# A change to a kernel

A Trainium2 kernel in raw Bass. Each change is traced through the code before it is run; then its result is given, and at the end why.

## The inputs

From the reference program:

~~~python
D_MODEL = 2048
BATCH = 1
SEQ = 256
DEPTH = 1
N_META = 16
GRID_W = 64
C_HY = 1024
HY_ORDER = 2
HY_EMB = 33
HY_HID = 64
SHORT_K = 3
C_FN = 1024
FN_GROUPS = 4
C_NA = 1024
NA_HEADS = 16
NA_HEAD_DIM = C_NA // NA_HEADS
NA_KH_MAX = 8
NA_KW = 16
NA_QB = 16
NA_KU = 32
N_BRANCH = 3
EPS = 1e-6
NEG_INF = -1e30
SPLIT_SIZES = ((HY_ORDER + 1) * C_HY, C_HY, C_FN, C_FN, 3 * C_NA, C_NA, N_BRANCH * D_MODEL)
N_IN = sum(SPLIT_SIZES)
kernel_name = 'hybrid_hyena_fnet_natten_encoder'
_drawn_inputs = setup_inputs
def setup_inputs(seed: int = 0) -> dict:
    key = jax.random.key(seed)
    ks = jax.random.split(key, 24)
    def nrm(k, shape, std):
        return std * jax.random.normal(k, shape, jnp.float32)
    L = SEQ + N_META
    decay0 = jnp.linspace(math.log(1e-2) / 1.5, math.log(1e-2) / 0.3, C_HY, dtype=jnp.float32)
    return {
        'x': nrm(ks[0], (BATCH, SEQ, D_MODEL), 1.0),
        'meta_tokens': nrm(ks[1], (N_META, D_MODEL), 1.0),
        'norm_g': 1.0 + nrm(ks[2], (DEPTH, D_MODEL), 0.02),
        'w_in': nrm(ks[3], (DEPTH, D_MODEL, N_IN), D_MODEL ** -0.5),
        'hy_conv_w': nrm(ks[4], (DEPTH, SHORT_K, (HY_ORDER + 1) * C_HY), SHORT_K ** -0.5),
        'hy_conv_b': nrm(ks[5], (DEPTH, (HY_ORDER + 1) * C_HY), 0.02),
        'hy_flt_w1': nrm(ks[6], (DEPTH, HY_EMB, HY_HID), HY_EMB ** -0.5),
        'hy_flt_b1': nrm(ks[7], (DEPTH, HY_HID), 0.1),
        'hy_flt_w2': nrm(ks[8], (DEPTH, HY_HID, HY_HID), HY_HID ** -0.5),
        'hy_flt_b2': nrm(ks[9], (DEPTH, HY_HID), 0.1),
        'hy_flt_w3': nrm(ks[10], (DEPTH, HY_HID, HY_HID), HY_HID ** -0.5),
        'hy_flt_b3': nrm(ks[11], (DEPTH, HY_HID), 0.1),
        'hy_flt_w4': nrm(ks[12], (DEPTH, HY_HID, HY_ORDER * 2 * C_HY), 0.5 * L ** -0.5),
        'hy_flt_freq': 1.0 + nrm(ks[13], (DEPTH, HY_HID), 0.1),
        'hy_decay': jnp.broadcast_to(decay0, (DEPTH, HY_ORDER, 2, C_HY)) + nrm(ks[14], (DEPTH, HY_ORDER, 2, C_HY), 0.1),
        'hy_skip': nrm(ks[15], (DEPTH, HY_ORDER, C_HY), 0.5),
        'na_rpb': nrm(ks[16], (DEPTH, NA_HEADS, 2 * NA_KH_MAX - 1, 2 * NA_KW - 1), 0.1),
        'na_meta_bias': nrm(ks[17], (DEPTH, NA_HEADS, N_META), 0.1),
        'w_branch_a': nrm(ks[18], (DEPTH, C_HY, D_MODEL), C_HY ** -0.5),
        'w_branch_b': nrm(ks[19], (DEPTH, C_FN, D_MODEL), C_FN ** -0.5),
        'w_branch_c': nrm(ks[20], (DEPTH, C_NA, D_MODEL), C_NA ** -0.5),
        'w_out': nrm(ks[21], (DEPTH, D_MODEL, D_MODEL), D_MODEL ** -0.5),
        'final_g': 1.0 + nrm(ks[22], (D_MODEL,), 0.02),
    }
def setup_inputs(seed=0):
    import zlib
    import numpy as np
    out = dict(_drawn_inputs(seed))
    spreads = {}
    factors = {'norm_g': 4.802,
     'hy_conv_b': 3.776,
     'na_rpb': 50.936,
     'na_meta_bias': 173.157,
     'final_g': 22.656}
    for name, (base, spread) in spreads.items():
        noise = np.random.default_rng([zlib.crc32(name.encode()), seed]).standard_normal(out[name].shape)
        drawn = base * np.exp(spread * noise) if base else spread * noise
        out[name] = jnp.asarray(drawn.astype(out[name].dtype))
    for name, factor in factors.items():
        out[name] = (out[name] * factor).astype(out[name].dtype)
    return out
~~~

## The kernel

This version passes the check below. Parts that the changes do not touch are left out, as marked.

~~~python
from contextlib import ExitStack
import math
import numpy as np
import concourse.bass as bass
from concourse import mybir
F32 = mybir.dt.float32
F32R = mybir.dt.float32r
ALU = mybir.AluOpType
ACT = mybir.ActivationFunctionType
D = 2048
L = 272
NM = 16
NG = L - NM
C = 1024
CC = 256
CH = C // CC
KT = D // 128
# ... lines 18 to 23 left out
HID, EMB = 64, 33
FFT_N = 2 * L
HL = L // 2
# ... lines 27 to 33 left out
WB = 2 * CC
# ... lines 35 to 38 left out
FK = CC // 2 + 1
# ... lines 40 to 48 left out
BLOCK_AT = {name: i for i, (name, _, _) in enumerate(BLOCKS)}
# ... lines 50 to 57 left out
    before = 2 + c * NBLK + BLOCK_AT[name] + 1
# ... lines 59 to 79 left out
def constants():
# ... lines 81 to 91 left out
    wide = [part[:, at:at + HL] for b in (2 * L, 3 * L) for part, at in ((hi, b), (lo, b), (hi, b + HL))]
    extra_bins = [part[:, at:at + NM] for part in (hi, lo) for at in (0, L)]
# ... lines 94 to 98 left out
    first, extra = slice(NM, NM + 128), slice(0, NM)
    te, to, tr = slice(NM, NM + 128), slice(NM + 128, L), slice(0, NM)
# ... lines 101 to 107 left out
    more = [part[:, 512 + 2 * NM * tt:512 + 2 * NM * tt + 2 * NM] for tt in range(2) for part in (hi, lo)]
# ... lines 109 to 130 left out
    for i, (p, n) in enumerate(TOK):
# ... lines 132 to 138 left out
def build(nc, x, meta, w_stream, filt_in, sym_in, fch_in, ftok_in, net_in, negt_in, mask_in, ident_in, params_in, w4,
# ... lines 140 to 151 left out
    stat = place("stat", [128, 16])
    raw_at = at[0]
    raw = place("raw", [128, 4, 8 * CC])
    at[0] = raw_at
    w_lo = place("w_lo", [128, 4, 2, 4 * CC], F32R)
    xn_at = at[0]
    xn_hi = place("xn_hi", [128, KT, L], F32R)
    xn_lo = place("xn_lo", [128, KT, L], F32R)
    w_hi = place("w_hi", [128, 2, 2, 4 * CC], F32R)
# ... lines 161 to 233 left out
    xin = place("xin", [128, 3, D])
    at[0] = attn_at
    net = place("net", [128, 3 * HID + 4 + L])
    mlpw, zt = net[:, 0:3 * HID + 4], net[0:EMB, 3 * HID + 4:]
# ... lines 238 to 241 left out
    m_hi = place("m_hi", [128, KT, NG], F32R)
    m_lo = place("m_lo", [128, KT, NG], F32R)
# ... lines 244 to 252 left out
    xg_hi = place("xg_hi", [128, KT, NG], F32R)
    at[0] = xn_at
    xg_lo = place("xg_lo", [128, KT, NG], F32R)
# ... lines 256 to 263 left out
    with ExitStack() as ctx:
        ps = ctx.enter_context(nc.psum_tensor("ps", [128, 8, 512], F32))
        def sem(name):
            return ctx.enter_context(nc.semaphore(name))
        w_landed = [sem(f"w_landed{i}") for i in range(4)]
        hi_done = sem("hi_done")
        lo_done = sem("lo_done")
        half_used = sem("half_used")
        out_mm = sem("out_mm")
        mt_mm = sem("mt_mm")
        x_landed = [sem(f"x_landed{i}") for i in range(3)]
# ... lines 275 to 280 stand in the diff
        mask_landed = sem("mask_landed")
        w4_landed = sem("w4_landed")
        dec_landed = sem("dec_landed")
        hid_hi = sem("hid_hi")
        hid_done = sem("hid_done")
        w4hi_done = sem("w4hi_done")
        w4lo_done = sem("w4lo_done")
        mlp_mm = sem("mlp_mm")
        mlp_red = sem("mlp_red")
        mlp_sin = sem("mlp_sin")
        x_sq = sem("x_sq")
# ... lines 292 to 364 left out
        f_std = sem("f_std")
        f_rstd = sem("f_rstd")
        f_done = sem("f_done")
        f1_done = sem("f1_done")
        out_written = sem("out_written")
        pool_link = sem("pool_link")
        zeroed = sem("zeroed")
        dve_link = sem("dve_link")
        block = ctx.enter_context(nc.Block())
# ... lines 374 to 386 stand in the diff
                sp.dma_start(raw[:, w % 4, :], w_stream[w]).then_inc(w_landed[w % 4], 16)
            sp.wait_ge(f_done, 1)
            sp.dma_start(out[0:128, :], hg[:, 0, :]).then_inc(out_written, 16)
            sp.wait_ge(f_done, 2)
            sp.dma_start(out[128:256, 0:D // 2], hg[:, 1, 0:D // 2]).then_inc(out_written, 16)
# ... lines 392 to 403 stand in the diff
                    pool.wait_ge(env_done, 3 * g)
                for rows in (slice(0, HID), slice(HID, 2 * HID)):
                    pool.dma_start(w4s[rows, :, :].rearrange("p d n -> p (d n)"), w4[g]).then_inc(w4_landed, 16)
                pool.dma_start(absd[:, :, :].rearrange("p d n -> p (d n)"),
                               decay[g].partition_broadcast(128)).then_inc(dec_landed, 16)
            for stacked in (sd_rest[0:STACK, :, :].rearrange("p d n -> p (d n)"), uT_hi[0:STACK, 2, :],
                            vT_rest[0:STACK, :], pT_rest[0:STACK, :]):
                nc.gpsimd.memset(stacked.bitcast(F32), 0.0).then_inc(zeroed, 1)
            def load_table(name, table, hi, lo, n):
                pool.dma_start(hi, table[:, 0:n]).then_inc(table_landed[name], 16)
                pool.dma_start(lo, table[:, n:]).then_inc(table_landed[name], 16)
            pool.wait_ge(x_landed[1], 16)
# ... lines 416 to 430 left out
            def make_bias(c):
                pool.wait_ge(b_landed, (c + 1) * 48)
                for hh in range(HC):
# ... lines 434 to 437 left out
                    nc.gpsimd.tensor_tensor(grid, toeplitz, msk, ALU.add)
# ... lines 439 to 445 left out
            pool.wait_ge(xt_mm, KT)
# ... lines 447 to 478 left out
        def pair_of():
# ... lines 480 to 483 left out
            return {kind: 2 * ((n + 1) % 4) for n, kind in enumerate(order)}, dict(zip(order[4:], order))
        PAIR, FORMER = pair_of()
        @block.tensor
        def _(pe):
# ... lines 488 to 494 left out
            def mlp_matmul(layer):
                if layer == 0:
                    pe.wait_ge(first_landed, 32)
                else:
                    pe.wait_ge(mlp_sin, layer)
                for part in range(2):
                    rows = slice(HID * part, HID * part + HID)
                    if layer == 0:
                        ins = mm(ps[rows, 3, 0:HL], mlpw[0:EMB, 0:HID], zt[:, HL * part:HL * part + HL], start=True, stop=True)
                    else:
                        ins = mm(ps[rows, 3, 0:HL], mlpw[rows, HID * layer:HID * layer + HID], hid[rows, :], start=True, stop=True)
                ins.then_inc(mlp_mm, 1)
            def turn_x(ks):
                for k in ks:
# ... lines 509 to 512 left out
                    for t, p in ((2, 0), (0, NM), (1, NM + 128)):
                        last = nc.tensor.transpose(ps[:, 4 + k % 4, p:p + 128], xin[:, t, 128 * k:128 * k + 128], ident[:, :])
# ... lines 515 to 561 left out
            def proj_half(w, bank, half, p0, nt):
                pe.wait_ge(lo_done, 2 * w + nt + 1)
                for k in range(8):
                    cols = slice(128 * k, 128 * k + 128)
                    last = three(ps[:, bank + nt, 0:L - p0], w_hi[:, w % 2, nt, cols], w_lo[:, w % 4, nt, cols],
                                 xn_hi[:, 8 * half + k, p0:L], xn_lo[:, 8 * half + k, p0:L], half == 0 and k == 0,
                                 half == 1 and k == 7)
                last.then_inc(half_used, 1)
            def proj_slab(w, bank, half, p0):
                for nt in range(2):
                    proj_half(w, bank, half, p0, nt)
            def first_slabs():
                for k in range(KT):
# ... lines 575 to 580 stand in the diff
                        last = three(ps[:, nt, 0:L], w_hi[:, w, nt, cols], w_lo[:, w, nt, cols], xn_hi[:, k, :], xn_lo[:, k, :],
                                     k == 0, k == KT - 1)
                        if kk == 7:
# ... lines 584 to 590 stand in the diff
                    for i in range(2):
                        dst = ps[:, bank, CC * t + 128 * i:CC * t + 128 * i + 128] if t < 2 else \
                            ps[0:n, bank + 1, 128 * i:128 * i + 128]
                        last = nc.tensor.transpose(dst, src[:, i, p:p + n], ident[:, :])
                last.then_inc(t_mm, 1)
            def forward(f, bank):
                fp, fn = TOK[f]
                for ri in range(2):
                    out_ap = ps[0:fn, bank, CC * ri:CC * ri + CC]
                    main, rest = L * ri + fp, (5 + ri) * L + fp
# ... lines 601 to 612 left out
            def inverse():
                for i in range(2):
                    chans = slice(128 * i, 128 * i + 128)
# ... lines 616 to 627 left out
            def scores(hh):
                for a in range(2):
                    ks = slice(NM, NM + L) if a == 0 else slice(0, L)
# ... lines 631 to 651 left out
            def fnet_channels(t, bank):
                p, n = TOK[t]
                cols = (slice(0, FK + 1), slice(FK - 1, 2 * FK), slice(0, 2 * FK))[t]
                for i in range(2):
                    last = three(ps[0:n, bank, cols], fi_hi[:, i, p:p + n], fi_lo[:, i, p:p + n], fch_hi[:, i, cols],
                                 fch_lo[:, i, cols], i == 0, i == 1)
# ... lines 658 to 668 left out
            def wide_slab(w, pair, a_hi, a_lo, k0, count, p0):
                for kh in range(2):
                    pe.wait_ge(lo_done, 2 * w + kh + 1)
                    for tt in range(2):
                        toks = slice(p0 + 128 * tt, p0 + 128 * tt + 128)
                        for kk in range(2):
                            k = k0 + 2 * kh + kk
                            cols = slice(WB * kk, WB * kk + WB)
                            last = three(ps[:, pair + tt, :], a_hi[:, k, toks], a_lo[:, k, toks], w_hi[:, w % 2, kh, cols],
                                         w_lo[:, w % 4, kh, cols], k == 0, k == count - 1)
                        if tt == 0 and w >= W3 and k == count - 1:
                            last.then_inc(out_mm, 1)
                    last.then_inc(half_used, 1)
            mlp_matmul(0)
            pe.wait_ge(ident_landed, 16)
            pe.wait_ge(meta_zeroed, 2)
            pe.wait_ge(meta_scaled, 1)
            pe.wait_ge(x_scaled, 1)
            pe.wait_ge(x1_scaled, 1)
# ... lines 688 to 697 stand in the diff
            pe.wait_ge(proj_read, 1)
            pe.wait_ge(table_landed["fch"], 32)
            fnet_channels(0, 4)
            fnet_channels(1, 5)
            for c in range(CH):
                for t in range(S1):
                    name, _, n = BLOCKS[t // 2]
                    if t % 2 == 0:
                        pe.wait_ge(proj_read, 1 + c * NBLK + t // 2 - (c == LAST and name == "fgate"))
                    if c == LAST and name in ("fin", "fgate"):
                        q = t - 14 if name == "fin" else t - 16
                        wide_slab(slab_of(c, t), PAIR["gate", 0, 0], xn_hi, xn_lo, 4 * q, KT, NM)
                    elif c == 0 and t == 0:
                        proj_half(EARLY, 0, 0, 0, 0)
                        pe.wait_ge(table_landed["filt"], 32)
                        filter_xy(0)
                        proj_half(EARLY, 0, 0, 0, 1)
# ... lines 715 to 837 left out
            for j in range(JW):
                for b in range(3):
# ... lines 840 to 842 left out
                    for q in range(4 if j or b else 0):
                        wide_slab(w, pair, xg_hi, xg_lo, 4 * q, KT, 0)
# ... lines 845 to 852 left out
            def last_slabs(pair):
                for tt in range(2):
                    toks = slice(128 * tt, 128 * tt + 128)
                    for q in (2, 3):
                        for kh in range(2):
                            if tt == 0:
                                pe.wait_ge(mlo_done, q + 1)
                                pe.wait_ge(lo_done, 2 * (NW - 4 + q) + kh + 1)
                            for kk in range(2):
                                k = 4 * q + 2 * kh + kk
                                cols = slice(WB * kk, WB * kk + WB)
                                last = three(ps[:, pair + tt, :], m_hi[:, k, toks], m_lo[:, k, toks],
                                             w_hi[:, q % 2, kh, cols], w_lo[:, q, kh, cols], False, k == KT - 1)
                    last.then_inc(out_mm, 1)
            for i in range(JW):
                pair = pair_free(("out", i))
                for q in range(4 if i < JW - 1 else 2):
                    pe.wait_ge(mlo_done, q + 1)
                    wide_slab(w, pair, m_hi, m_lo, 4 * q, KT, 0)
# ... lines 872 to 876 left out
        def _(act):
            A = nc.scalar.activation
            def split(w, part):
                act.wait_ge(w_landed[w % 4], (w // 4 + 1) * 16)
                if w > 1:
                    act.wait_ge(half_used, 2 * (w - 2) + part + 1)
                A(w_hi[:, w % 2, part, :], raw[:, w % 4, 1024 * part:1024 * part + 1024], ACT.Copy).then_inc(hi_done, 1)
            def split_both(w):
                for part in range(2):
                    split(w, part)
            def square(t):
                n = TOK[t][1]
                act.wait_ge(x_landed[t], 16)
                if t < 2:
                    act.wait_ge(x_sq, t + 1)
                A(ps[0:n, 4:8, :].rearrange("p a n -> p (a n)"), xin[0:n, t, :], ACT.Square,
                  accum_out=stat[0:n, t:t + 1]).then_inc(x_sq, 1)
            def deviation(t, squares_):
                n = TOK[t][1]
                act.wait_ge(x_sq, squares_)
                A(stat[0:n, 8 + t:9 + t], stat[0:n, t:t + 1], ACT.Sqrt, scale=1.0 / D, bias=stat[0:n, 11:12]).then_inc(x_std, 1)
            def sine(layer):
                act.wait_ge(mlp_red, layer + 1)
                A(hid[:, :], red[:, 0, :], ACT.Sin).then_inc(mlp_sin, 1)
            def turned_high(ks):
                for k in ks:
                    act.wait_ge(xt_mm, k + 1)
# ... lines 904 to 928 stand in the diff
            turned_high(range(14, KT))
            def weights4(g):
                act.wait_ge(w4_landed, 32 * g + 32)
                A(w4_hi[:, :, :], w4s[:, :, :], ACT.Copy).then_inc(w4hi_done, 1)
                act.wait_ge(dec_landed, 16 * g + 16)
                A(absd[:, :, :], absd[:, :, :], ACT.Abs).then_inc(dec_abs, 1)
                act.wait_ge(dec_abs, g + 1)
            weights4(0)
            sine(2)
            act.wait_ge(mlp_sin, 3)
            for part in range(2):
                ins = A(hid_s[0:HID, HL * part:HL * part + HL], hid[HID * part:HID * part + HID, :], ACT.Copy)
# ... lines 941 to 947 left out
            def sd_high(g, tt):
                n = TOK[tt][1]
                act.wait_ge(sd_done, 3 * g + tt + 1)
                if tt < 2:
                    ins = A(sd_hi[:, tt, :, :], sd[:, :, :], ACT.Copy)
                else:
                    A(sd_rest[0:n, :, :], sd[0:n, :, :], ACT.Copy)
                    ins = A(sd_rest[32:32 + n, :, :], sd[0:n, :, :], ACT.Copy)
                ins.then_inc(sdhi_done, 1)
            def keep_x(g):
# ... lines 958 to 961 left out
                A(kspec[:, o_, 0, :, :].rearrange("p r n -> p (r n)"), ps[:, 7, :], ACT.Copy).then_inc(kx_evac, 1)
            def keep_f(g):
# ... lines 964 to 966 left out
                A(kspec[0:NM, g % 2, 2, :, :].rearrange("p r n -> p (r n)"), ps[2 * NM:3 * NM, 7, :],
                  ACT.Copy).then_inc(kf_half, 1)
# ... lines 969 to 1004 left out
            def evac(c, name, b):
# ... lines 1006 to 1017 left out
                elif name == "q":
                    for hh in range(HC):
                        r = slice(64 * (hh % 2), 64 * (hh % 2) + 64)
                        ins = A(q_two[r, hh, :].rearrange("p (r n) -> p r n", r=4),
                                ps[r, bank + hh // 2, 0:NG].rearrange("p (r n) -> p r n", r=4)[:, :, ::-1], ACT.Copy, scale=0.125)
                elif name == "k":
                    act.wait_ge(yb_done, c + 1)
                    for odd in range(2):
                        for rows in (0, 64):
                            ins = A(k_hi[rows:rows + 64, odd:HC:2, 0:L], ps[64 * odd:64 * odd + 64, bank:bank + 2, 0:L], ACT.Copy)
                    ins.then_inc(khi_done, 1)
                    act.wait_ge(khi_done, c + 1)
                    ins = A(k_hi[:, :, L:L + NM], k_hi[:, :, 0:NM].bitcast(F32), ACT.Copy)
                elif name == "fin":
                    act.wait_ge(fi_done, c + 2)
                    A(fi_hi[:, :, :], fi[:, :, :], ACT.Copy).then_inc(fihi_done, 1)
# ... lines 1034 to 1042 left out
            def turned(n_th, done, dst, rest, bank, ready, w=CC, twin=32):
                act.wait_ge(ready, n_th)
                A(dst, ps[:, bank, :].rearrange("p (t n) -> p t n", t=2), ACT.Copy)
                A(rest[0:NM], ps[0:NM, bank + 1, 0:w], ACT.Copy)
                A(rest[twin:twin + NM], ps[0:NM, bank + 1, 0:w], ACT.Copy).then_inc(done, 1)
            def turned_values(c):
                act.wait_ge(t_mm, c * 3 + 2)
                A(v_two[:, :, 0:64], ps[:, 4, :].rearrange("p (b n) -> p b n", n=64), ACT.Copy)
                A(vT_rest[0:NM], ps[0:NM, 5, 0:CC], ACT.Copy)
                A(vT_rest[32:32 + NM], ps[0:NM, 5, 0:CC], ACT.Copy).then_inc(t_hi, 1)
            def attended(c, hh):
                r = slice(64 * (hh % 2), 64 * (hh % 2) + 64)
                low = slice(64 - 64 * (hh % 2), 128 - 64 * (hh % 2))
# ... lines 1056 to 1060 left out
                A(o[r, hh // 2, :].rearrange("p (r n) -> p r n", r=4),
                  ps[low, 7, NG:2 * NG].rearrange("p (r n) -> p r n", r=4)[:, :, ::-1], ACT.Copy).then_inc(o_half, 1)
            def spectra(c, fs, order):
                for f in fs:
                    n = TOK[f][1]
                    if f == 2:
                        act.wait_ge(fwd_mm, c * 6 + (3 * order + 3))
                        A(extra[0:NM, :, :].rearrange("p r n -> p (r n)"), ps[2 * NM:3 * NM, 4, :], ACT.Copy).then_inc(fx_half, 1)
# ... lines 1069 to 1072 left out
                    ins = A(y_hi[0:n, f, :, :], prod[0:n, 2, :, :], ACT.Copy)
                    if f == 2:
                        ins = A(y_hi[32:32 + n, f, :, :], prod[0:n, 2, :, :], ACT.Copy)
                    ins.then_inc(yhi_done, 1)
            def soft(c, hh):
                act.wait_ge(smax_done, c * HC + hh + 1)
                for a in range(2):
                    ins = A(sco[:, a, :], sco[:, a, :], ACT.Exp, bias=stat[:, 2 + a:3 + a], accum_out=stat[:, 4 + a:5 + a])
                ins.then_inc(exp_done, 1)
            def split_branch(b):
                act.wait_ge(y_landed[b], 16)
                A(yb_hi[:, b, :, :].rearrange("p k n -> p (k n)"), y_raw[:, PLACE[b], :], ACT.Copy).then_inc(bhi_done, 1)
# ... lines 1085 to 1093 left out
            def channels_high(f, second):
                if not second:
                    for r in range(2):
                        half = slice(FK * r, FK * r + FK)
                        act.wait_ge(n1_mm, f * 3 + r + 1)
                        A(p2_hi[:, r, half], ps[:, 4 + r, half], ACT.Copy).then_inc(n1_hi, 1)
                else:
                    act.wait_ge(n1_mm, f * 3 + 3)
                    for row in (0, 32):
                        ins = A(p2_hi[row:row + NM, 2, :], ps[0:NM, 4, 0:2 * FK], ACT.Copy)
                    ins.then_inc(n1_hi, 1)
            act.wait_ge(xt_lo, KT)
# ... lines 1106 to 1110 left out
            split(4, 0)
            sd_high(0, 1)
            envelope(0, 2)
            split(4, 1)
# ... lines 1115 to 1119 left out
            for c in range(0, CH):
                for t in range(S1):
                    filter_step(c, t, 0)
                    split(slab_of(c, t) + 2, 0)
# ... lines 1124 to 1126 left out
                    split(slab_of(c, t) + 2, 1)
# ... lines 1128 to 1161 left out
            def merged_high(j):
                act.wait_ge(mt_mm, j + 1)
                pair = PAIR["turn", j]
                A(m_hi[:, 4 * j:4 * j + 4, :].rearrange("p k n -> p (k n)"),
                  ps[:, pair:pair + 2, :].rearrange("p a n -> p (a n)"), ACT.Copy).then_inc(mhi_done, 1)
# ... lines 1167 to 1179 left out
            A(stat[:, 12:13], ident[:, 0:1], ACT.Sqrt)
# ... lines 1181 to 1188 left out
            for tt in range(2):
# ... lines 1190 to 1192 left out
                A(stat[:, 8 + tt:9 + tt], fsq[:, tt, JW - 1:JW], ACT.Sqrt, scale=1.0 / D, bias=stat[:, 4 + tt:5 + tt]).then_inc(f_std, 1)
            act.wait_ge(f_rstd, 2)
            act.wait_ge(hg_done, 2 * JW)
            A(hg[:, 1, D // 2:], hg[:, 1, D // 2:], ACT.Copy, scale=stat[:, 7:8]).then_inc(f1_done, 1)
# ... lines 1197 to 1199 left out
        def _(dve):
            V = nc.vector
            def lo_part(dst, src, hi):
                return V.tensor_tensor(dst, src, hi.bitcast(F32), ALU.subtract)
            def split(w, part):
                dve.wait_ge(hi_done, 2 * w + part + 1)
                lo_part(w_lo[:, w % 4, part, :], raw[:, w % 4, 1024 * part:1024 * part + 1024],
                        w_hi[:, w % 2, part, :]).then_inc(lo_done, 1)
            def split_both(w):
                for part in range(2):
                    split(w, part)
# ... lines 1211 to 1216 left out
            def mlp_steps(layer, ns):
                c1 = float(np.float32(6.28125))
                c2 = float(np.float32(TWO_PI - c1))
                c3 = float(np.float32(TWO_PI - c1 - c2))
                for n in ns:
                    if n == 0:
                        dve.wait_ge(mlp_mm, layer + 1)
                        link(V.tensor_scalar(red[:, 0, :], ps[:, 3, 0:HL], mlpw[:, 3 * HID + layer:3 * HID + layer + 1],
                                             mlpw[:, 3 * HID + 3:3 * HID + 4], ALU.add, ALU.mult))
                    elif n == 1:
                        link(V.tensor_scalar(red[:, 1, :], red[:, 0, :], 1.0 / TWO_PI, MAGIC, ALU.mult, ALU.add))
                    elif n == 2:
                        link(V.tensor_scalar(red[:, 2, :], red[:, 1, :], -MAGIC, None, ALU.add))
                    elif n == 3:
                        link(V.scalar_tensor_tensor(red[:, 1, :], red[:, 2, :], -c1, red[:, 0, :], ALU.mult, ALU.add))
                    elif n == 4:
                        link(V.scalar_tensor_tensor(red[:, 3, :], red[:, 2, :], -c2, red[:, 1, :], ALU.mult, ALU.add))
                    elif n == 5:
                        link(V.scalar_tensor_tensor(red[:, 1, :], red[:, 2, :], -c3, red[:, 3, :], ALU.mult, ALU.add))
                    else:
                        V.tensor_scalar(red[:, 0, :], red[:, 1, :], CLAMP, -CLAMP, ALU.min, ALU.max).then_inc(mlp_red, 1)
            def deviation(t, nth):
                n = TOK[t][1]
                dve.wait_ge(x_std, nth)
                V.reciprocal(stat[0:n, 12 + t:13 + t], stat[0:n, 8 + t:9 + t]).then_inc(x_rstd, 1)
                dve.wait_ge(x_rstd, nth)
            def turned_low(ks):
                for k in ks:
                    dve.wait_ge(xt_hi, k + 1)
                    V.scalar_tensor_tensor(xn_lo[:, k, :], ps[:, 4 + k % 4, 0:L], params[:, NGC + k:NGC + k + 1],
                                           xn_hi[:, k, :].bitcast(F32), ALU.mult, ALU.subtract).then_inc(xt_lo, 1)
            def weights4_low(g):
# ... lines 1249 to 1280 stand in the diff
                cols = slice(HL * part, HL * part + HL)
                ins = lo_part(hid_s[HID:2 * HID, cols], hid[HID * part:HID * part + HID, :], hid_s[0:HID, cols])
            ins.then_inc(hid_done, 1)
            def sum_and_difference(g, tt):
                n, m = TOK[tt][1], 3 * g + tt
                env = envel[0:n, m % 2, :, :]
                dve.wait_ge(env_done, m + 1)
                if tt == 0:
                    link(V.memset(env[0:1, 1, :], 0.0))
                dve.wait_ge(h4_mm, m + 1)
                V.tensor_tensor(hm[0:n, :, :].rearrange("p d n -> p (d n)"), ps[0:n, 6 + (tt == 1), :],
                                env.rearrange("p d n -> p (d n)"), ALU.mult).then_inc(h4_read, 1)
# ... lines 1293 to 1295 left out
                V.tensor_tensor(sd[0:n, 0, :], hm[0:n, 0, :], hm[0:n, 1, :], ALU.add)
                V.tensor_tensor(sd[0:n, 1, :], hm[0:n, 0, :], hm[0:n, 1, :], ALU.subtract).then_inc(sd_done, 1)
            def sd_low(g, tt):
                n, m = TOK[tt][1], 3 * g + tt
                dve.wait_ge(sdhi_done, m + 1)
                if tt < 2:
                    lo_part(sd_lo[:, tt, :, :], sd[:, :, :], sd_hi[:, tt, :, :]).then_inc(sdlo_done, 1)
                else:
                    lo_part(sd_rest[64:64 + n, :, :], sd[0:n, :, :], sd_rest[0:n, :, :]).then_inc(sdlo_done, 1)
            def sum_f(g):
                dve.wait_ge(kf_half, g + 1)
                rows = kspec[0:NM, g % 2, 2, :, :].rearrange("p r n -> p (r n)")
                V.tensor_tensor(rows, rows, ps[0:NM, 7, :], ALU.add).then_inc(kf_evac, 1)
            def both_bins(g):
# ... lines 1310 to 1315 left out
                V.tensor_tensor(even, even, odd, ALU.add).then_inc(k_done, 1)
# ... lines 1317 to 1352 left out
            def fold_fin(c, b):
# ... lines 1354 to 1359 left out
                V.tensor_tensor(fi[:, :, NM:NM + 128], src[:, :, 1:129], fi[:, :, NM + 128:L], ALU.add)
                link(V.tensor_tensor(fi[:, :, 0:7], src[:, :, 129:136], fi[:, :, 7:14], ALU.add))
                V.tensor_tensor(fi[:, :, NM + 128:L], src[:, :, 1:129], fi[:, :, NM + 128:L], ALU.subtract)
                V.tensor_tensor(fi[:, :, 7:14], src[:, :, 129:136], fi[:, :, 7:14], ALU.subtract).then_inc(fi_done, 1)
            def fin_low(c):
                dve.wait_ge(fihi_done, c + 2)
                lo_part(fi_lo[:, :, :], fi[:, :, :], fi_hi[:, :, :]).then_inc(proj_read, 1)
            def evac(c, name, b):
# ... lines 1368 to 1375 left out
                if name in ("u", "x1", "x2"):
                    dst = {"u": u, "x1": x1, "x2": x2}[name]
                    t0 = {"u": 0, "x1": 8, "x2": 16}[name]
                    def tap(j, i, to, frm):
                        return V.scalar_tensor_tensor(dst[:, i, to], ps[:, bank + i, frm],
                                                      params[:, bass.ds(c * 2 + (CW + 24 * j + t0 + i), 1)], dst[:, i, to],
                                                      ALU.mult, ALU.add)
                    p0 = L - BLOCKS[b][2]
                    tap(0, 0, slice(p0 + 1, L), slice(0, L - p0 - 1))
                    link(tap(0, 1, slice(p0 + 1, L), slice(0, L - p0 - 1)))
                    tap(2, 0, slice(p0, L - 1), slice(1, L - p0))
                    ins = tap(2, 1, slice(p0, L - 1), slice(1, L - p0))
                elif name == "q":
                    for hh in range(HC):
                        r, other = (slice(64 * ((hh + n) % 2), 64 * ((hh + n) % 2) + 64) for n in range(2))
                        ins = V.scalar_tensor_tensor(q_two[other, hh, :].rearrange("p (r n) -> p r n", r=4),
                                                     ps[r, bank + hh // 2, 0:NG].rearrange("p (r n) -> p r n", r=4)[:, :, ::-1], 0.125,
                                                     q_two[r, hh, :].rearrange("p (r n) -> p r n", r=4).bitcast(F32),
                                                     ALU.mult, ALU.subtract)
                elif name == "k":
                    dve.wait_ge(h4_read, 6 * c + 6)
                    for odd in range(2):
                        r = slice(64 * odd, 64 * odd + 64)
                        for rows in (0, 64):
                            ins = lo_part(k_lo[rows:rows + 64, odd:HC:2, 0:L], ps[r, bank:bank + 2, 0:L],
# ... lines 1401 to 1403 left out
                else:
                    ins = V.scalar_tensor_tensor(gate[:, :, :], gate[:, :, :], 1.0, src16, ALU.add, ALU.mult)
                ins.then_inc(proj_read, 1)
            def turned(n_th, hi_ready, done, dst, hi, rest, bank, w=CC, row=64):
                dve.wait_ge(hi_ready, n_th)
                lo_part(dst, ps[:, bank, :].rearrange("p (t n) -> p t n", t=2), hi)
                lo_part(rest[row:row + NM], ps[0:NM, bank + 1, 0:w], rest[0:NM]).then_inc(done, 1)
            def straight(c, f, order):
# ... lines 1412 to 1418 left out
                if f == 2:
                    dve.wait_ge(fx_half, c * 2 + order + 1)
                    link(V.tensor_tensor(extra[0:NM, :, :], extra[0:NM, :, :], bank, ALU.add))
# ... lines 1422 to 1424 left out
                V.tensor_tensor(prod[0:n, 0, :, :], bank, kspec[0:n, order, f, :, :], ALU.mult)
                return bank
            def crossed(f, order, bank):
                n = TOK[f][1]
                link(V.tensor_tensor(prod[0:n, 1, :, :], bank, kspec[0:n, order, f, ::-1, :], ALU.mult))
                V.tensor_tensor(prod[0:n, 2, 0, :], prod[0:n, 0, 0, :], prod[0:n, 0, 1, :], ALU.subtract)
                V.tensor_tensor(prod[0:n, 2, 1, :], prod[0:n, 1, 0, :], prod[0:n, 1, 1, :], ALU.add).then_inc(y_full, 1)
            def spectrum_low(c, f, order):
                n = TOK[f][1]
                dve.wait_ge(yhi_done, c * 6 + (3 * order + f + 1))
                lo_part(y_lo[0:n, f, :, :] if f < 2 else y_hi[64:64 + n, f, :, :], prod[0:n, 2, :, :],
                        y_hi[0:n, f, :, :]).then_inc(ylo_done, 1)
            def fold(src):
                mirror = src[:, :, ::-1]
                V.tensor_tensor(folded[:, :, NM:NM + 128], src[:, :, 0:128], mirror[:, :, 0:128], ALU.add)
                V.tensor_tensor(folded[:, :, NM + 128:L], src[:, :, 0:128], mirror[:, :, 0:128], ALU.subtract)
                V.tensor_tensor(folded[:, :, 0:NM // 2], src[:, :, 128:HL], mirror[:, :, 128:HL], ALU.add)
                V.tensor_tensor(folded[:, :, NM // 2:NM], src[:, :, 128:HL], mirror[:, :, 128:HL],
                                ALU.subtract).then_inc(fold_done, 1)
            def unfold(c, src, skip, p0):
                even = prod[:, 0, :, 0:HL]
                link(V.tensor_copy(even, ps[:, 4:6, HL:L]))
                link(V.tensor_tensor(even, even, ps[:, 4:6, 0:HL], ALU.add))
                for i in range(2):
                    by = params[:, c * 2 + skip + i:c * 2 + skip + i + 1]
                    V.scalar_tensor_tensor(u[:, i, p0:HL], src[:, i, p0:HL], by, even[:, i, p0:HL], ALU.mult, ALU.add)
                    ins = V.scalar_tensor_tensor(u[:, i, HL:L][:, ::-1], src[:, i, HL:L][:, ::-1], by, even[:, i, :],
                                                 ALU.mult, ALU.add)
                link(ins)
                V.tensor_tensor(u[:, :, p0:HL], u[:, :, p0:HL], ps[:, 4:6, L + p0:L + HL], ALU.add)
# ... lines 1455 to 1457 left out
            def biased(c, hh):
# ... lines 1459 to 1461 left out
                V.memset(stat[:, 11:12], 0.0)
                for a in range(2):
                    b0 = NM + 2 * GRID_W if a == 0 else 0
                    ins = V.tensor_tensor_reduce(sco[:, a, :], ps[:, 6 + a, 0:L], bias_t[:, hh, b0:b0 + L], 1.0, -3.0e38,
                                                 ALU.add, ALU.max, stat[:, 6 + a:7 + a])
                link(ins)
                V.tensor_scalar(stat[:, 2:4], stat[:, 6:8], -1.0, None, ALU.mult).then_inc(smax_done, 1)
            def normalized(c, hh):
                dve.wait_ge(exp_done, c * HC + hh + 1)
                link(V.reciprocal(stat[:, 8:10], stat[:, 4:6]))
                for a in range(2):
                    ins = V.tensor_scalar(sco[:, a, :], sco[:, a, :], stat[:, 8 + a:9 + a], None, ALU.mult)
                ins.then_inc(p_done, 1)
            def turned_values(c):
                dve.wait_ge(t_hi, c * 3 + 2)
                lo_part(v_two[:, :, 64:128], ps[:, 4, :].rearrange("p (b n) -> p b n", n=64), v_two[:, :, 0:64])
                lo_part(vT_rest[64:64 + NM], ps[0:NM, 5, 0:CC], vT_rest[0:NM]).then_inc(t_lo, 1)
            def attended(c, hh):
                r = slice(64 * (hh % 2), 64 * (hh % 2) + 64)
                dve.wait_ge(o_half, c * HC + hh + 1)
                rows = o[r, hh // 2, :].rearrange("p (r n) -> p r n", r=4)
                V.tensor_tensor(rows, rows, ps[r, 7, NG:2 * NG].rearrange("p (r n) -> p r n", r=4)[:, :, ::-1],
                                ALU.add).then_inc(o_done, 1)
            def channels_low(f, second):
                if not second:
                    for r in range(2):
                        dve.wait_ge(n1_hi, f * 3 + r + 1)
                        half = slice(FK * r, FK * r + FK)
                        lo_part(p2_lo[:, r, half], ps[:, 4 + r, half], p2_hi[:, r, half]).then_inc(n1_lo, 1)
                else:
                    dve.wait_ge(n1_hi, f * 3 + 3)
                    lo_part(p2_hi[64:64 + NM, 2, :], ps[0:NM, 4, 0:2 * FK], p2_hi[0:NM, 2, :]).then_inc(n1_lo, 1)
            def fourier_gated(f, gate_read):
# ... lines 1495 to 1498 left out
                V.scalar_tensor_tensor(ystage[:, :, :], ps[:, 4, :].rearrange("p (i n) -> p i n", i=2), 0.5,
                                       gate[:, :, :], ALU.mult, ALU.mult).then_inc(yb_done, 1)
            def split_branch(b):
                dve.wait_ge(bhi_done, b + 1)
                lo_part(yb_lo[:, b, :, :].rearrange("p k n -> p (k n)"), y_raw[:, PLACE[b], :],
# ... lines 1504 to 1510 left out
            split(4, 0)
            sd_low(0, 1)
            sum_and_difference(0, 2)
            split(4, 1)
# ... lines 1515 to 1519 left out
            for c in range(0, CH):
                for t in range(S1):
# ... lines 1522 to 1526 left out
                    split(slab_of(c, t) + 2, 0)
# ... lines 1528 to 1535 left out
                    split(slab_of(c, t) + 2, 1)
# ... lines 1537 to 1565 left out
                    if t == 9:
                        dve.wait_ge(inv_mm, c * 2 + 1)
                        unfold(c, u, SK, 0)
                        link(V.tensor_tensor(x1[:, :, :], x1[:, :, :], u[:, :, :], ALU.mult))
# ... lines 1570 to 1585 left out
                    if t == 15:
                        attended(c, 3)
                        link(V.tensor_tensor(u[:, :, NM:L], u[:, :, NM:L], x2[:, :, NM:L], ALU.mult))
                        dve.wait_ge(y_written, c * 48 + 16)
                        V.scalar_tensor_tensor(ystage[:, :, :], u[:, :, NM:L], 0.5, gate[:, :, :], ALU.mult, ALU.mult).then_inc(ya_done, 1)
                    if t in (16, 17) and c < LAST:
                        channels_low(c + 1, t == 17)
                    if t == 17:
                        dve.wait_ge(y_written, c * 48 + 32)
                        dve.wait_ge(proj_read, blocks_read(c, "ngate"))
                        V.scalar_tensor_tensor(ystage[:, :, :], o[:, :, :], 0.5, gate[:, :, :], ALU.mult, ALU.mult).then_inc(yc_done, 1)
# ... lines 1597 to 1605 left out
            def merged_low(j):
                dve.wait_ge(mhi_done, j + 1)
                pair = PAIR["turn", j]
                lo_part(m_lo[:, 4 * j:4 * j + 4, :].rearrange("p k n -> p (k n)"),
                        ps[:, pair:pair + 2, :].rearrange("p a n -> p (a n)"),
                        m_hi[:, 4 * j:4 * j + 4, :].rearrange("p k n -> p (k n)")).then_inc(mlo_done, 1)
            def weighted(j, b):
# ... lines 1613 to 1616 left out
                if b == 0:
# ... lines 1618 to 1621 left out
                    V.tensor_tensor(msum[:, :, :], mgate[:, m % 2, :, :], ps[:, pair:pair + 2, :], ALU.mult).then_inc(br_read, 1)
                else:
                    V.tensor_tensor(mterm[:, :, :], mgate[:, m % 2, :, :], ps[:, pair:pair + 2, :], ALU.mult).then_inc(br_read, 1)
                    dve.wait_ge(br_read, m + 1)
                    ins = V.tensor_tensor(msum[:, :, :], msum[:, :, :], mterm[:, :, :], ALU.add)
# ... lines 1627 to 1643 left out
            def other_blocks(tt):
                dve.wait_ge(f_sq, 2 * JW - 2)
                link(V.tensor_reduce(stat[:, tt:tt + 1], fsq[:, tt, 0:JW - 1], mybir.AxisListType.X, ALU.add))
                V.tensor_scalar(stat[:, 4 + tt:5 + tt], stat[:, tt:tt + 1], 1.0 / D, EPS, ALU.mult, ALU.add).then_inc(f_var, 1)
            def add_block(i, tt):
                cols = slice(WB * i, WB * i + WB)
# ... lines 1650 to 1655 left out
                V.tensor_tensor(h[:, tt, cols], h[:, tt, cols], ps[:, PAIR["out", i] + tt, :], ALU.add).then_inc(h_sum, 1)
                dve.wait_ge(h_sum, 2 * i + tt + 1)
                V.tensor_tensor(hg[:, tt, cols], h[:, tt, cols], fg[:, cols], ALU.mult).then_inc(hg_done, 1)
# ... lines 1659 to 1671 left out
            def reciprocal_deviation(tt):
                dve.wait_ge(f_std, tt + 1)
                V.reciprocal(stat[:, 6 + tt:7 + tt], stat[:, 8 + tt:9 + tt]).then_inc(f_rstd, 1)
# ... lines 1675 to 1677 left out
            V.tensor_scalar(hg[:, 0, :], hg[:, 0, :], stat[:, 6:7], None, ALU.mult).then_inc(f_done, 1)
# ... lines 1679 to 1681 left out
            V.tensor_scalar(hg[:, 1, 0:D // 2], hg[:, 1, 0:D // 2], stat[:, 7:8], None, ALU.mult).then_inc(f_done, 1)
# ... lines 1683 to 1714 left out
def kernel(x, meta_tokens, norm_g, w_in, hy_conv_w, hy_conv_b, hy_flt_w1, hy_flt_b1, hy_flt_w2, hy_flt_b2, hy_flt_w3,
# ... lines 1716 to 1723 left out
    arrays = {
        "x": host(x)[0],
        "meta": np.pad(host(meta_tokens).reshape(NM, D), ((0, 32 - NM), (0, 0))),
        "w_stream": slab_stream(host(w_in)[0], host(w_branch_a)[0], host(w_branch_b)[0], host(w_branch_c)[0], host(w_out)[0]),
        **{n + "_in": np.concatenate(t, axis=1) for n, t in tables.items()},
        "net_in": np.concatenate([np.pad(host(hy_flt_w1)[0], ((0, HID - EMB), (0, 0))), host(hy_flt_w2)[0], host(hy_flt_w3)[0],
                                  np.stack([host(hy_flt_b1)[0], host(hy_flt_b2)[0], host(hy_flt_b3)[0],
                                            host(hy_flt_freq)[0]], axis=1),
                                  np.pad(zT, ((0, HID - EMB), (0, 0)))], axis=1),
# ... lines 1733 to 1737 left out
        "w4": host(hy_flt_w4)[0].reshape(HID, 2, 2, CH, CC).transpose(3, 1, 0, 2, 4).reshape(NG_F, HID, 2 * CC),
# ... lines 1739 to 1750 left out
~~~

## The check

Each version is built for the chip and then run in the instruction-level simulator with its race detector on. The run must end, and the outputs must be finite and agree with the reference within bounds. A version can fail by a data race, a semaphore race, a deadlock, NaN or inf, wrong values, a read of memory that it has not written, or a refusal by the build. The simulator fills memory that was never written with NaN and refuses most reads of bytes that still belong to an earlier tile. The race detector takes semaphore waits and drains, with what follows from them, as order. Queue order serves between TensorE's matmuls and transposes, except in the row-tile case below; on another engine it does not order a compute instruction's write after an earlier compute instruction's read, whatever the distance. It also counts as data races, when nothing orders them, two engines on one PSUM bank and 32-partition quadrant, reads included; two matmuls from different row tiles of one tiling mode into one bank and quadrant; and two Pool instructions in which different Q7 cores both read or both write the same 16 partitions, the cores being counted from each operand's start partition. A wait on an engine's compute instruction covers its earlier compute instructions. Most reads of SBUF or PSUM bytes last written under another tensor's name are refused, padding included.

## Change 1, to the kernel above

~~~diff
--- before.py
+++ after.py
@@ -275,6 +275,9 @@
         first_landed = sem("first_landed")
         meta_scaled = sem("meta_scaled")
         meta_zeroed = sem("meta_zeroed")
+        half_landed = sem("half_landed")
+        later_hi = sem("later_hi")
+        later_lo = sem("later_lo")
         ident_landed = sem("ident_landed")
         small_landed = sem("small_landed")
         table_landed = {n: sem(f"{n}_landed") for n in ("filt", "sym", "fch", "ftok")}
@@ -374,13 +377,15 @@
         SMALL = 10
         @block.sync
         def _(sp):
-            sp.dma_start(net[0:HID, :], net_in).then_inc(first_landed, 16)
-            sp.dma_start(net[HID:128, 0:3 * HID + 4], net_in[:, 0:3 * HID + 4]).then_inc(first_landed, 16)
             sp.dma_start(xin[0:32, 2, :], meta).then_inc(x_landed[2], 16)
             sp.dma_start(xin[:, 0, :], x[0:128, :]).then_inc(x_landed[0], 16)
             sp.dma_start(xin[:, 1, :], x[128:256, :]).then_inc(x_landed[1], 16)
             sp.dma_start(ident[:, :], ident_in).then_inc(ident_landed, 16)
-            for w in range(4):
+            sp.dma_start(net[0:HID, :], net_in).then_inc(first_landed, 16)
+            sp.dma_start(net[HID:128, 0:3 * HID + 4], net_in[:, 0:3 * HID + 4]).then_inc(first_landed, 16)
+            sp.dma_start(raw[:, 0, 0:1024], w_stream[0][:, 0:1024]).then_inc(half_landed, 16)
+            sp.dma_start(raw[:, 0, 1024:2048], w_stream[0][:, 1024:2048]).then_inc(w_landed[0], 16)
+            for w in range(1, 4):
                 sp.dma_start(raw[:, w, :], w_stream[w]).then_inc(w_landed[w], 16)
             for w in range(4, NW):
                 sp.wait_ge(half_used, 2 * (w - 3))
@@ -392,12 +397,12 @@
             sp.wait_ge(out_written, 48)
         @block.gpsimd
         def _(pool):
+            for n, rows in enumerate((slice(32, 64), slice(64, 128))):
+                nc.gpsimd.memset(xin[rows, 2, :], 0.0).then_inc(meta_zeroed, 1)
+                pool.wait_ge(meta_zeroed, n + 1)
             pool.dma_start(params[:, :], params_in).then_inc(small_landed, 16)
             pool.dma_start(negt[:, :], negt_in).then_inc(small_landed, 16)
             pool.dma_start(mask[:, :], mask_in).then_inc(mask_landed, 16)
-            for n, rows in enumerate((slice(32, 64), slice(64, 128))):
-                nc.gpsimd.memset(xin[rows, 2, :], 0.0).then_inc(meta_zeroed, 1)
-                pool.wait_ge(meta_zeroed, n + 1)
             def load_filter(g):
                 if g:
                     pool.wait_ge(h4_mm, 3 * g)
@@ -575,6 +580,8 @@
                     w, kk = k // 8, k % 8
                     cols = slice(128 * kk, 128 * kk + 128)
                     pe.wait_ge(xt_lo, k + 1)
+                    if k == 4:
+                        pe.wait_ge(later_lo, 2)
                     for nt in range(2):
                         if kk == 0:
                             pe.wait_ge(lo_done, 2 * w + nt + 1)
@@ -584,7 +591,7 @@
                             last.then_inc(half_used, 1)
                     if k + 4 < KT:
                         turn_x(range(k + 4, k + 5))
-                    if k in (1, 8):
+                    if k in (3, 10):
                         mlp_matmul(1 + k // 8)
             def turn(src, bank):
                 for t, (p, n) in enumerate(TOK):
@@ -688,10 +695,11 @@
             turn_x(range(4))
             first_slabs()
             proj_half(2, 2, 0, NM, 0)
+            pe.wait_ge(mlp_red, 3)
+            proj_half(2, 2, 0, NM, 1)
             pe.wait_ge(hid_done, 1)
             make_h4(0, 0)
             make_h4(0, 1)
-            proj_half(2, 2, 0, NM, 1)
             proj_half(3, 2, 1, NM, 0)
             make_h4(0, 2)
             proj_half(3, 2, 1, NM, 1)
@@ -904,25 +912,27 @@
                     A(xn_hi[:, k, :], ps[:, 4 + k % 4, 0:L], ACT.Copy, scale=params[:, NGC + k:NGC + k + 1]).then_inc(xt_hi, 1)
             act.wait_ge(eps_set, 1)
             A(stat[:, 15:16], stat[:, 11:12], ACT.Sqrt)
-            square(2)
             deviation(2, 1)
             square(0)
             deviation(0, 2)
             square(1)
             deviation(1, 3)
             act.wait_ge(small_landed, 32)
-            split(0, 0)
+            act.wait_ge(half_landed, 16)
+            A(w_hi[:, 0, 0, :], raw[:, 0, 0:1024], ACT.Copy).then_inc(hi_done, 1)
+            act.wait_ge(w_landed[0], 16)
+            A(w_hi[:, 0, 1, 0:512], raw[:, 0, 1024:1536], ACT.Copy).then_inc(hi_done, 1)
             turned_high(range(1))
-            split(0, 1)
-            turned_high(range(1, 2))
+            A(w_hi[:, 0, 1, 512:1024], raw[:, 0, 1536:2048], ACT.Copy).then_inc(later_hi, 1)
+            turned_high(range(1, 4))
             sine(0)
-            turned_high(range(2, 5))
+            turned_high(range(4, 5))
             split(1, 0)
             turned_high(range(5, 7))
             split(1, 1)
-            turned_high(range(7, 9))
+            turned_high(range(7, 10))
             sine(1)
-            turned_high(range(9, 12))
+            turned_high(range(10, 12))
             split(2, 0)
             turned_high(range(12, 14))
             split(2, 1)
@@ -1249,32 +1259,47 @@
                 dve.wait_ge(w4hi_done, g + 1)
                 lo_part(w4_lo[:, :, :], w4s[:, :, :], w4_hi[:, :, :]).then_inc(w4lo_done, 1)
             V.memset(stat[:, 11:12], EPS).then_inc(eps_set, 1)
+            dve.wait_ge(x_landed[2], 16)
+            V.tensor_tensor_reduce(ps[0:NM, 4:8, :].rearrange("p a n -> p (a n)"), xin[0:NM, 2, :], xin[0:NM, 2, :], 1.0, 0.0,
+                                   ALU.mult, ALU.add, stat[0:NM, 2:3]).then_inc(x_sq, 1)
             dve.wait_ge(first_landed, 32)
-            mlp_steps(0, range(7))
             deviation(2, 1)
             V.tensor_scalar(xin[0:NM, 2, :], xin[0:NM, 2, :], stat[0:NM, 14:15], None, ALU.mult).then_inc(meta_scaled, 1)
             deviation(0, 2)
             V.tensor_scalar(xin[:, 0, :], xin[:, 0, :], stat[:, 12:13], None, ALU.mult).then_inc(x_scaled, 1)
+            mlp_steps(0, range(5))
             deviation(1, 3)
             for cols in (slice(0, D // 2), slice(D // 2, D)):
                 V.tensor_scalar(xin[:, 1, cols], xin[:, 1, cols], stat[:, 13:14], None, ALU.mult).then_inc(x1_scaled, 1)
             dve.wait_ge(small_landed, 32)
-            split(0, 0)
+            def split_rows(part, later):
+                cols = slice(512 * later, 512 * later + 512)
+                return lo_part(w_lo[:, 0, part, cols], raw[:, 0, 1024 * part:1024 * part + 1024][:, cols], w_hi[:, 0, part, cols])
+            dve.wait_ge(hi_done, 1)
+            split_rows(0, 0).then_inc(lo_done, 1)
             turned_low(range(1))
-            split(0, 1)
+            dve.wait_ge(hi_done, 2)
+            split_rows(1, 0).then_inc(lo_done, 1)
             turned_low(range(1, 3))
-            for k in range(3, 7):
+            mlp_steps(0, range(5, 7))
+            turned_low(range(3, 4))
+            split_rows(0, 1).then_inc(later_lo, 1)
+            dve.wait_ge(later_hi, 1)
+            split_rows(1, 1).then_inc(later_lo, 1)
+            turned_low(range(4, 5))
+            split(1, 0)
+            for k in range(5, 9):
                 turned_low(range(k, k + 1))
-                mlp_steps(1, range(2 * (k - 3), min(2 * (k - 3) + 2, 7)))
-                if k in (4, 6):
-                    split(1, (k - 4) // 2)
-            turned_low(range(7, 10))
-            for k in range(10, 14):
-                turned_low(range(k, k + 1))
-                mlp_steps(2, range(2 * (k - 10), min(2 * (k - 10) + 2, 7)))
-                if k in (11, 13):
-                    split(2, (k - 11) // 2)
-            turned_low(range(14, KT))
+                mlp_steps(1, range(2 * (k - 5), min(2 * (k - 5) + 2, 7)))
+                if k == 6:
+                    split(1, 1)
+            turned_low(range(9, 12))
+            split(2, 0)
+            turned_low(range(12, 13))
+            mlp_steps(2, range(2))
+            turned_low(range(13, KT))
+            mlp_steps(2, range(2, 7))
+            split(2, 1)
             weights4_low(0)
             dve.wait_ge(hid_hi, 1)
             for part in range(2):
~~~

### Trace

1. Hunks in order.
- New semaphores: `half_landed`, `later_hi`, `later_lo`.
- SP queue: the `xin` and `ident` loads now come before the `net` loads. Slab 0 is loaded as two halves of `raw[:, 0, :]`, on `half_landed` and `w_landed[0]`. Slabs 1 to 3 are as before.
- Pool: the two memsets of `xin[32:128, 2, :]` move ahead of three loads.
- PE: `later_lo` >= 2 at k = 4. MLP matmuls move from k = 1, 8 to k = 3, 10. `proj_half(2, 2, 0, NM, 1)` moves ahead of `hid_done`, behind `mlp_red` >= 3.
- ACT: `square(2)` is gone. Slab 0's high part is cut into 1024 + 512 + 512 columns, and the turns and sines are regrouped.
- DVE: a `tensor_tensor_reduce` replaces `square(2)`, writing banks 4 to 7 and `stat[0:16, 2:3]`. Slab 0's low part is cut into four, and the MLP steps are regrouped.

2. Is the new reduce well formed? `biased` passes scale, seed, op0, op1 and accumulator in the same positions. Here they are 1.0, 0.0, mult, add, so column 2 receives the sum of squares. Each operand is [16, 2048], and the output is four 512-word banks in fp32. The Trainium skill's PSUM page allows 4-byte VectorE writes there. Both inputs start at partition 0. `deviation(2, 1)` reads `stat[0:n, t:t+1]`, which is column 2 for t = 2.

3. Who orders the reduce? It waits for `x_landed[2]` >= 16, which `square(2)` used to do. ACT's `square(0)` writes the same banks 4 to 7, but waits `x_sq` >= 1, given only by the reduce. `square(1)` waits 2, the count after `square(0)`. ACT cannot add to `x_sq` before its wait of 1 passes, so no wait can be met by a different increment. PE is in bank 3 for `mlp_matmul(0)`, and its transposes into banks 4 to 7 follow `meta_scaled`, `x_scaled` and `x1_scaled`.

4. The in-place scaling of `xin[0:NM, 2, :]` now follows a read of the same bytes on the same engine. Does queue order alone hold it? No: reduce gives `x_sq` 1, ACT's deviation waits for it and gives `x_std` 1, and DVE's `deviation` waits for that. The write is ordered through semaphores. Rows 16 to 31 come from the meta load, and PE inherits its landing through `meta_scaled`. Rows 32 to 127 come under `meta_zeroed` 2. The Pool move touches no shared byte.

5. Slab 0, landing. `raw[:, 0, 0:1024]` is part 0 and 1024:2048 is part 1. ACT waits `half_landed` 16, then `w_landed[0]` 16. The slab 4 load brings `w_landed[0]` to 32, matching `(w // 4 + 1) * 16` = 32. It is issued after `half_used` >= 2, and so cannot mix with the first 16.

6. `w_lo` is placed at `raw_at`, so it lies over `raw`, and `w_lo[:, 0, part, c]` is byte for byte `raw[:, 0, 1024*part + c]`. Could a low write destroy a raw value still to be read?
- `split_rows(0, 0)` writes raw columns 0:512 after `hi_done` 1, when ACT has read all of 0:1024.
- `split_rows(1, 0)` writes 1024:1536 after `hi_done` 2, when ACT has read exactly those. ACT's third copy reads 1536:2048, disjoint.
- `split_rows(0, 1)` reads and writes 512:1024, last written by the DMA as `raw`, with the high part already under `hi_done` 1.
- `split_rows(1, 1)` follows `later_hi` 1.

No read finds the other name's bytes.

7. PE's use of slab 0: k = 0 to 3 takes columns 0:512 under `lo_done` 1 and 2. k = 4 to 7 takes 512:1024, and `later_lo` >= 2 stands before the nt loop at k = 4. The last reads, at k = 7, give `half_used` 1 and 2, so SP's reload of slot 0 waits for all of them. Slab 1's increments are `hi_done` 3, 4 and `lo_done` 3, 4, as `split(1, part)` and PE expect, since the later pieces use their own semaphores.

8. Bank 3. `proj_half(2, 2, 0, NM, 1)` writes bank 2 + 1 = 3, where MLP layer 2's product lies. DVE reads it in step 0 of `mlp_steps(2, range(2))`, and `mlp_red` 3 comes from step 6 afterwards. The new wait therefore covers that read. Layer 1 overwrites layer 0's product behind `mlp_sin` 1, which follows `mlp_red` 1. `make_h4` still follows `hid_done` 1, and its banks 6 and 7 are separate from banks 2 and 3. Slab 3 still accumulates after slab 2.

9. Do the MLP steps survive the cut? Layer 0 runs 0..4, then 5 and 6, with `red` untouched by the printed work between. Layer 1 at k = 5..8 gives 0-1, 2-3, 4-5, 6: seven steps. Layer 2 gives 0-1, then 2..6. Step 0 of a layer overwrites `red[:, 0, :]` after `mlp_mm`, which follows the previous sine.

10. Deadlock, first trips. Turns 0..3 need no slab. ACT: high 0, later piece, highs 1..3, sine 0. DVE: lows 0, 1, 2 (`xt_hi` 3), steps 5-6, so sine 0 proceeds; low 3; later pieces. PE: k = 0..3, turning 4..7, then `mlp_matmul(1)` on `mlp_sin` 1. ACT high 4 needs turn 4, issued after k = 0. DVE low 4 lets k = 4 go.

11. Middle. ACT: split(1,0), highs 5, 6, split(1,1), highs 7..9, sine 1. DVE: split(1,0), low 5 with steps 0-1 on `mlp_mm` 2 (already issued), low 6 and split(1,1), low 7, low 8 and `mlp_red` 2. Low 8 needs `xt_hi` 9, before sine 1 on ACT. High 9 needs turn 9, after PE k = 5, needing `xt_lo` 6 and `later_lo` 2: both earlier.

12. End. ACT: highs 10, 11, split(2,0) on `half_used` 1, highs 12, 13, split(2,1), highs 14, 15. DVE lows 9..11, split(2,0), low 12, then `mlp_mm` 3 from PE k = 10, which needs `xt_lo` 11 and `mlp_sin` 2: met. Lows 13..15 need turn 15, after k = 11. Then `mlp_red` 3 and split(2,1), `lo_done` 6. PE's moved half wants both, and neither needs that half. ACT's `weights4(0)` and `sine(2)` follow without a ring. The waits inside `turn_x` are left out.

13. Removed waits: `square(2)`'s wait for the meta load moved to DVE; `hid_done` before bank 3 is replaced by `mlp_red` 3. The `net` loads still carry `first_landed` 32 before PE and DVE read them.

14. No fault is found on the printed lines. The riskiest new access is the split of slab 0 in overlaid memory, closed by `pe.wait_ge(later_lo, 2)` and `dve.wait_ge(later_hi, 1)`. Next comes the bank 3 write, closed by `pe.wait_ge(mlp_red, 3)`. The forecast is a pass, with the hidden placements of `red` and `hid` as the remaining doubt.

Verdict before the run: it passes the check (chance of passing: 88 in 100).

### Result

The version passed the check.

## Why change 1 passed

A near version failed with a data race:

~~~text
PsumBankConflict: PSUM bank conflict (core 0): PE WRITE(ps) and the earlier DVE READ(ps) both use PSUM bank 3, partitions 0-31, and nothing orders them: the earlier instruction is DVE instruction #49 and engine PE is only synchronized with DVE instructions through #48.
[cut]
~~~

From that version to this one:

~~~diff
--- before.py
+++ after.py
@@ -696,4 +696,5 @@
             first_slabs()
             proj_half(2, 2, 0, NM, 0)
+            pe.wait_ge(mlp_red, 3)
             proj_half(2, 2, 0, NM, 1)
             pe.wait_ge(hid_done, 1)
@@ -1295,7 +1296,9 @@
             turned_low(range(9, 12))
             split(2, 0)
-            turned_low(range(12, KT))
+            turned_low(range(12, 13))
+            mlp_steps(2, range(2))
+            turned_low(range(13, KT))
+            mlp_steps(2, range(2, 7))
             split(2, 1)
-            mlp_steps(2, range(7))
             weights4_low(0)
             dve.wait_ge(hid_hi, 1)
~~~

The easiest place to break is PSUM bank 3. `proj_half(2, 2, 0, NM, 1)` writes bank 2 + 1 = 3, and the change moves it ahead of `pe.wait_ge(hid_done, 1)`. DVE reads layer 2's product there as `ps[:, 3, 0:HL]` in step 0 of `mlp_steps(2, ...)`.

In the near version DVE ran `split(2, 1)` before `mlp_steps(2, range(7))`. The only printed wait in that half is `lo_done` >= 2·2 + 1 + 1 = 6, which `split(2, 1)` gives. PE therefore knew DVE only up to that split, and the step 0 read came after it. The message reports PE synchronized through #48 and the bank 3 read as #49. These are likely the split and step 0.

The passing version orders the pair in two ways. `pe.wait_ge(mlp_red, 3)` waits for step 6, which follows step 0. All of layer 2's steps also now precede `split(2, 1)`, so `lo_done` 6 covers the read too. By the printed code either would order it. Each alone is not run.

The check's rule decides the case: two engines on one bank and quadrant need an order, and a wait on an engine's compute instruction covers its earlier compute instructions. The Trainium skill's PSUM page also makes an overlap of a TensorE write and a VectorE read there a hardware error.

The trace in hindsight. The forecast was right. Step 8 decided it: it named the bank 3 write, the step 0 read and `mlp_red` 3, which is the near version's faulty pair. It did not say that `lo_done` 6 now covers the same read, though step 12 gives the order that shows it. The result settles the doubt in step 14 about the hidden placements of `red` and `hid`, and the `turn_x` waits left out in step 12, for this check. The bank numbers of `make_h4` in step 8 rest on the DVE read `6 + (tt == 1)`, since its body is left out.

To carry over. When a matmul into a reused PSUM bank moves ahead of a wait, find the last read of that bank on the other engine. Then check that a semaphore PE still waits for is raised by that read, by a later compute instruction or drain on its engine, or by an instruction that follows a wait for one of these, as `mlp_sin` 1 follows `mlp_red` 1.
